# A change to a kernel

A Trainium2 kernel in raw Bass. Each change is traced through the code before it is run; then its result is given, and at the end why.

## The inputs

From the reference program:

~~~python
D_MODEL = 1024
BATCH = 1
SEQ = 512
DEPTH = 1
DEC_BATCH = 1
DEC_SEQ = 2048
PAST_LEN = 128
N_MEM = 256
BRANCH_W = 512
N_BRANCH = 3
EPS = 1e-6
GLA_HEADS = 4
GLA_DK = 64
GLA_DV = 128
GLA_RANK = 16
GLA_TAU = 16.0
GLA_CHUNK = 64
GLA_Q = GLA_HEADS * GLA_DK
GLA_V = GLA_HEADS * GLA_DV
DIFF_HEADS = 4
DIFF_HD = 64
DIFF_DV = 2 * DIFF_HD
DIFF_QK = DIFF_HEADS * 2 * DIFF_HD
DIFF_V = DIFF_HEADS * DIFF_DV
Q_BLOCK = 128
CROSS_HEADS = 4
CROSS_HD = 128
CROSS_Q = CROSS_HEADS * CROSS_HD
SPLITS = (GLA_Q, GLA_Q, GLA_V, 2 * GLA_RANK, BRANCH_W,
          DIFF_QK, DIFF_QK, DIFF_V, BRANCH_W,
          CROSS_Q, BRANCH_W, N_BRANCH * D_MODEL)
IN_COLS = GLA_Q * 2 + GLA_V + 2 * GLA_RANK + BRANCH_W + DIFF_QK * 2 + DIFF_V + BRANCH_W + CROSS_Q + BRANCH_W + N_BRANCH * D_MODEL
kernel_name = "hybrid_gla_diffattn_memxattn_encoder"
_drawn_inputs = setup_inputs
def setup_inputs(seed: int = 0) -> dict:
    key = jax.random.key(seed)
    ks = jax.random.split(key, 17)
    f32 = jnp.float32
    nrm = lambda k, s: jax.random.normal(k, s, f32)
    return {
        "x_prompt": nrm(ks[0], (BATCH, SEQ, D_MODEL)),
        "x_sample": nrm(ks[1], (DEC_BATCH, DEC_SEQ, D_MODEL)),
        "mem_prompt": nrm(ks[2], (BATCH, N_MEM, D_MODEL)),
        "mem_sample": nrm(ks[3], (DEC_BATCH, N_MEM, D_MODEL)),
        "norm_g": 1.0 + 0.02 * nrm(ks[4], (DEPTH, D_MODEL)),
        "w_in": nrm(ks[5], (DEPTH, D_MODEL, IN_COLS)) * D_MODEL ** -0.5,
        "gla_gate_w2": nrm(ks[6], (DEPTH, 2, GLA_RANK, GLA_Q)) * GLA_RANK ** -0.5,
        "gla_gate_b": 0.1 * nrm(ks[7], (DEPTH, 2, GLA_Q)),
        "gla_norm_g": 1.0 + 0.02 * nrm(ks[8], (DEPTH, GLA_DV)),
        "diff_lambda": 0.1 * nrm(ks[9], (DEPTH, 4, DIFF_HD)),
        "diff_norm_g": 1.0 + 0.02 * nrm(ks[10], (DEPTH, DIFF_DV)),
        "mem_norm_g": 1.0 + 0.02 * nrm(ks[11], (DEPTH, D_MODEL)),
        "w_mem_kv": nrm(ks[12], (DEPTH, D_MODEL, 2 * CROSS_Q)) * D_MODEL ** -0.5,
        "w_branch": nrm(ks[13], (DEPTH, N_BRANCH, BRANCH_W, D_MODEL)) * BRANCH_W ** -0.5,
        "w_out": nrm(ks[14], (DEPTH, D_MODEL, D_MODEL)) * D_MODEL ** -0.5,
        "final_norm_g": 1.0 + 0.02 * nrm(ks[15], (D_MODEL,)),
    }
def setup_inputs(seed=0):
    import zlib
    import numpy as np
    out = dict(_drawn_inputs(seed))
    spreads = {}
    factors = {'norm_g': 3.57,
     'gla_gate_b': 4.502,
     'gla_norm_g': 8.0,
     'diff_lambda': 8.0,
     'diff_norm_g': 8.0,
     'mem_norm_g': 8.0,
     'final_norm_g': 2.859}
    for name, (base, spread) in spreads.items():
        noise = np.random.default_rng([zlib.crc32(name.encode()), seed]).standard_normal(out[name].shape)
        drawn = base * np.exp(spread * noise) if base else spread * noise
        out[name] = __import__('jax').numpy.asarray(drawn.astype(out[name].dtype))
    for name, factor in factors.items():
        out[name] = (out[name] * factor).astype(out[name].dtype)
    return out
~~~

## The kernel

This version passes the check below. Parts that the changes do not touch are left out, as marked.

~~~python
import concourse.bass as bass
from concourse import mybir
from contextlib import ExitStack
import numpy as np
FP32 = mybir.dt.float32
FP32R = mybir.dt.float32r
I32 = mybir.dt.int32
ALU = mybir.AluOpType
ACT = mybir.ActivationFunctionType
AXX = mybir.AxisListType.X
P = 128
D = 1024
KT = D // P
SEQS = (512, 2048)
TOK = sum(SEQS)
N_MEM = 256
MEM = 2 * N_MEM
ROWS = TOK + MEM
CH = 512
# ... lines 20 to 23 left out
GV = 128
RANK = 16
TAU = 16.0
W = 512
N_FEAT = 16
GQ_BLOCK, GK_BLOCK, DQ_BLOCK, DK_BLOCK, CQ_BLOCK = 0, 2, 4, 8, 12
# ... lines 30 to 42 left out
class Mem:
# ... lines 44 to 46 left out
    def sb(self, name, shape, dtype=FP32, side="left"):
        return self.ctx.enter_context(self.nc.sbuf_tensor(f"{self.phase}_{name}", shape, dtype, side=side))
    def ps(self, name, shape):
        return self.ctx.enter_context(self.nc.psum_tensor(f"{self.phase}_{name}", shape, FP32))
    def sem(self, name):
        s = self.nc.alloc_semaphore(f"{self.phase}_{name}")
        self.allocated.append(s)
        return s
    def block(self, used, last=False):
        def clear():
            used.extend(self.allocated)
            if last:
                self.nc.clear_and_free_semaphores(used)
                used.clear()
                self.nc.all_engine_barrier()
        self.ctx.callback(clear)
        return self.ctx.enter_context(self.nc.Block())
    def sems(self, name, n):
        return [self.sem(f"{name}{i}") for i in range(n)]
def rows(ap, start, n):
    return ap[bass.ds(start, n), :]
def block3(ap, i):
    return ap[bass.ds(i, 1)].rearrange("o p k c -> p (o k) c")
class Early:
    RAW = 4
    def __init__(self, nc, ctx):
        m = Mem(nc, ctx, "early")
        self.raw = m.sb("raw", [P, self.RAW, KT, P])
        self.glr = m.sb("glr", [4 * RANK + 1, 2, P])
        self.decay_w = m.sb("decay_w", [4 * RANK + 1, 2 * H * GK])
        self.w_in = [m.sems(f"w_in_{which}", self.RAW) for which in ("forward", "backward")]
        self.glr_in = m.sems("glr_in", 2)
        self.decay_in = m.sem("decay_in")
        self.ones_ready = m.sem("ones_ready")
    def load_w(self, sp, which, w_zg, units):
        for u, (_, n) in enumerate(units[:self.RAW]):
            sp.dma_start(self.raw[:, u], w_zg[n]).then_inc(self.w_in[which][u], 16)
    def load_gates(self, sp, narrowT, w2):
        sp.dma_start(self.decay_w[:, :], w2).then_inc(self.decay_in, 16)
        for j in range(2):
# ... lines 87 to 97 stand in the diff
        self.table_in = m.sem("table_in")
# ... lines 99 to 109 stand in the diff
            rows_of = slice(HD * i, HD * (i + 1))
            for half in range(2):
                on = slice(HD * half, HD * (half + 1))
                sp.dma_start(self.q_high[on, b, i].bitcast(FP32), self.featT[DQ_BLOCK + h, rows_of, tok]).then_inc(self.q_in[b], 16)
                sp.dma_start(self.q_low[on, b, i].bitcast(FP32), self.featT_lo[h, rows_of, tok]).then_inc(self.q_in[b], 16)
    def load_near(self, sp):
        sp.dma_start(self.table[:, self.near], self.alibi[:, self.near]).then_inc(self.table_in, 16)
    def load_far(self, sp):
        sp.dma_start(self.table[:, :self.near.start], self.alibi[:, :self.near.start]).then_inc(self.table_in, 16)
        sp.dma_start(self.table[:, self.near.stop:], self.alibi[:, self.near.stop:]).then_inc(self.table_in, 16)
class Chain:
    def __init__(self, engine, semaphore, base=0):
        self.engine, self.semaphore, self.base, self.n = engine, semaphore, base, 0
    def __call__(self, instruction):
        self.n += 1
        instruction.then_inc(self.semaphore, 1)
        self.engine.wait_ge(self.semaphore, self.base + self.n)
RSQRT_STEPS = 11
def rsqrt(step, dve, out, v, tmp):
    step(dve.tensor_scalar(tmp.bitcast(I32), v.bitcast(I32), 1, None, ALU.logical_shift_right))
    step(dve.tensor_scalar(out.bitcast(I32), tmp.bitcast(I32), -1.0, float(0x5F3759DF), ALU.mult, ALU.add))
    for _ in range(3):
        step(dve.tensor_tensor(tmp, out, out, ALU.mult))
        step(dve.scalar_tensor_tensor(tmp, tmp, -0.5, v, ALU.mult, ALU.mult))
        step(dve.scalar_tensor_tensor(out, tmp, 1.5, out, ALU.add, ALU.mult))
def rsqrt_by_psum(step, dve, out, v, tmp):
    step(dve.tensor_scalar(tmp.bitcast(I32), v.bitcast(I32), 1, None, ALU.logical_shift_right))
    step(dve.tensor_scalar(out.bitcast(I32), tmp.bitcast(I32), -1.0, float(0x5F3759DF), ALU.mult, ALU.add))
    for _ in range(3):
        step(dve.scalar_tensor_tensor(tmp, v, -0.5, out, ALU.mult, ALU.mult))
        step(dve.tensor_tensor(tmp, tmp, out, ALU.mult))
        step(dve.scalar_tensor_tensor(out, tmp, 1.5, out, ALU.add, ALU.mult))
def product3(pe, out, a_hi, a_lo, b_hi, b_lo, first, last):
    pe.matmul(out, a_hi, b_hi, start=first, stop=False)
    pe.matmul(out, a_hi, b_lo, start=False, stop=False)
    return pe.matmul(out, a_lo, b_hi, start=False, stop=last)
def phase_project(nc, used, h, early, w_zg, w2, ident, x_all, gains, ident_dram, w_stream, w_narrow, w_values, w_mem, w_mem_values, hT_hi, hT_lo, featT, featT_lo, narrowT, values,
                  memkT, mem_v):
    with ExitStack() as ctx:
        m = Mem(nc, ctx, "proj")
        HD = 64
        BANKS, TT, COLS, SLOTS, OUTS, NC = 4, CH // P, W // P, 2, 3, TOK // CH
# ... lines 152 to 159 left out
        first_unit = [min(u for u, x in enumerate(units) if x[1] == c) for c in range(NC + 1)] + [len(units)]
# ... lines 161 to 165 left out
        stream_units = [u for u, x in enumerate(units) if x[0] == "stream"]
        stream_pieces = [n for n, x in enumerate(pieces) if x[0] == "stream"]
        piece_of = {u: n for u, n in zip(stream_units, stream_pieces)}
        order_of = {n: i for i, n in enumerate(stream_pieces)}
        split_at = {}
        for n, x in enumerate(pieces):
# ... lines 172 to 208 left out
        def in_parts(u):
            kind, c, i, _ = units[u]
            return kind == "stream" and c < MEMC and DQ_BLOCK <= i < CQ_BLOCK
        part_units = [u for u in range(len(units)) if in_parts(u)]
        narrow_units = [u for u, x in enumerate(units) if x[0] == "narrow"]
# ... lines 214 to 223 left out
        def split_into(n):
# ... lines 225 to 227 left out
            if kind == "values":
                cols = slice(col * P, (col + 1) * P)
                return wv_hi[:, i, :, cols], wv_lo[:, i, :, cols]
# ... lines 231 to 235 left out
        def _(sp):
# ... lines 237 to 259 left out
            for c in range(NC):
                for s in range(STREAM):
                    load_piece(RESIDENT + c * STREAM + s)
                    if s in (0, 1, 7, 8):
                        load_x((c + 1) * TT + (0, 1, 7, 8).index(s))
# ... lines 265 to 271 left out
        def _(act):
# ... lines 273 to 289 left out
            def store_h(c):
                cols = slice(c * CH, (c + 1) * CH)
                act.wait_ge(hi_ready, TT * (c + 1))
                act.dma_start(hT_hi[:, :, cols].rearrange("k p t -> p k t"), h_hi[:, c % 2].bitcast(FP32)).then_inc(h_stored[c % 2], 16)
                act.wait_ge(lo_ready, TT * (c + 1))
                act.dma_start(hT_lo[:, :, cols].rearrange("k p t -> p k t"), h_lo[:, c % 2].bitcast(FP32)).then_inc(h_stored[c % 2], 16)
            def store_low(u):
                _, c, i, _ = units[u]
                n = part_units.index(u)
                act.wait_ge(low_out, n + 1)
                act.dma_start(featT_lo[i - DQ_BLOCK, :, c * CH:(c + 1) * CH], out_lo[:, n % 2].bitcast(FP32)).then_inc(low_stored[n % 2], 16)
            def evacuate(u):
                kind, c, i, t = units[u]
                act.wait_ge(unit_done, u + 1)
                if u >= OUTS:
                    act.wait_ge(stored[u % OUTS], 16 * (u // OUTS))
                    if in_parts(u - OUTS):
                        act.wait_ge(low_out, part_units.index(u - OUTS) + 1)
                if in_parts(u):
                    scale = HD ** -0.5 / SLOPES[i - DQ_BLOCK] if i < DK_BLOCK else 1.0
                    act.activation(out[:, u % OUTS].bitcast(FP32R), acc[:, u % BANKS], ACT.Copy, scale=scale).then_inc(evacuated, 1)
                else:
                    filled = slice(0, 2 * NR if kind == "narrow" else P)
# ... lines 313 to 316 left out
                tok = slice(c * CH + t * P, c * CH + (t + 1) * P)
                cols = slice(c * CH, (c + 1) * CH)
                if kind == "narrow":
                    dst = narrowT[:, cols]
                elif kind == "values":
                    dst = mem_v[t * P:(t + 1) * P, :] if c == MEMC else values[i][tok, :]
                else:
                    dst = memkT[i] if c == MEMC else featT[i, :, cols]
# ... lines 325 to 338 left out
            for u, (kind, c, i, t) in enumerate(units):
# ... lines 340 to 360 left out
        def _(dve):
# ... lines 362 to 375 left out
            def low(n):
                c, t = divmod(n, TT)
                dve.wait_ge(hi_ready, n + 1)
                for j in range(2):
                    half = slice(4 * j, 4 * j + 4)
# ... lines 381 to 391 left out
            def low_part(u):
                i, n = units[u][2], part_units.index(u)
                scale = HD ** -0.5 / SLOPES[i - DQ_BLOCK] if i < DK_BLOCK else 1.0
# ... lines 395 to 400 left out
            low(0)
            norm(1)
            for n in range(1, TT):
                if n + 1 < TT:
                    norm(n + 1)
                low(n)
            for u, (kind, c, i, t) in enumerate(units):
# ... lines 408 to 415 left out
                if c < NC and 0 <= j < TT and r == 3:
                    low((c + 1) * TT + j)
# ... lines 418 to 427 left out
        def _(pe):
# ... lines 429 to 435 left out
            def first_product():
                tok = slice(0, P)
                pe.wait_ge(hi_ready, 1)
                for half in range(2):
                    cols = slice(half * CH // 2, (half + 1) * CH // 2)
                    pe.wait_ge(hi_resident, (half + 1) * COLS // 2)
                    for k in range(KT):
                        pe.matmul(acc[:, 0, cols], h_hi[:, 0, k, tok], wv_hi[:, 0, k, cols], start=half == 0 and k == 0, stop=False)
# ... lines 444 to 450 left out
            def product(u):
                kind, c, i, t = units[u]
                b = c % 2
                if u >= BANKS:
                    pe.wait_ge(evacuated, u - BANKS + 1)
                    if in_parts(u - BANKS):
                        pe.wait_ge(low_out, part_units.index(u - BANKS) + 1)
# ... lines 458 to 476 left out
                for k in range(KT):
                    if kind == "values":
                        tok = slice(t * P, (t + 1) * P)
# ... lines 480 to 487 left out
            for u, (kind, c, i, t) in enumerate(units):
# ... lines 489 to 500 left out
def gla_matrices():
    sums = np.zeros((2, P, 2, P), np.float32)
# ... lines 503 to 505 left out
    for n, half in enumerate(LEVELS):
        block, odd = x // half, (x // half) % 2 == 1
        pairs[0, n] = odd & (s // half == block - 1)
    sums[1] = sums[0, ::-1, :, ::-1]
    pairs[1] = pairs[0, :, ::-1, ::-1]
    picked = np.zeros((P, 2, len(LEVELS), P // 2), np.int32)
    for d in range(2):
        for n, half in enumerate(LEVELS):
# ... lines 514 to 516 left out
    half = LEVELS[n]
# ... lines 518 to 520 left out
class Dense:
    RAW, WEIGHTS, OUTS, PER = Early.RAW, 3, 2, 3 * KT
    def __init__(self, m, h, early, which, held, hT_hi, hT_lo, w_zg, zg, units, targets, silu, banks):
        self.dram = hT_hi, hT_lo, w_zg, zg
# ... lines 525 to 528 left out
        self.first_of = [min(u for u, (c, _) in enumerate(units) if c == chunk) for chunk in self.chunks] + [len(units)]
# ... lines 530 to 545 left out
    def place(self, u):
        c, n = self.units[u]
        return c, n, self.chunks.index(c)
    def load_h(self, sp, index):
        hT_hi, hT_lo, _, _ = self.dram
        c, b = self.chunks[index], index % self.buffers
        cols = slice(c * CH, (c + 1) * CH)
        if index >= self.buffers:
            sp.wait_ge(self.unit_done, self.first_of[index - self.buffers + 1])
        for k in range(KT):
            sp.dma_start(self.h_hi[:, b, k].bitcast(FP32), hT_hi[k][:, cols]).then_inc(self.h_in[b], 16)
            sp.dma_start(self.h_lo[:, b, k].bitcast(FP32), hT_lo[k][:, cols]).then_inc(self.h_in[b], 16)
    def load_w(self, sp, u):
# ... lines 559 to 561 left out
        sp.dma_start(self.raw[:, u % self.RAW], self.dram[2][self.place(u)[1]]).then_inc(self.w_in[u % self.RAW], 16)
    def store(self, sp, u):
        c, n, _ = self.place(u)
        sp.wait_ge(self.evacuated, u + 1)
        sp.dma_start(self.dram[3][n, :, c * CH:(c + 1) * CH], self.out[:, u % self.OUTS]).then_inc(self.out_stored[u % self.OUTS], 16)
    def begin_transfers(self, sp):
        for index in range(self.held, self.buffers):
            self.load_h(sp, index)
    def transfers(self, sp, slot):
        for u in self.ended[slot]:
            self.load_w(sp, u + self.RAW)
            self.store(sp, u)
            if u + 1 in self.first_of:
                index = self.first_of.index(u + 1) - 1 + self.buffers
                if index < len(self.chunks):
                    self.load_h(sp, index)
# ... lines 578 to 606 left out
    def low(self, pool, u):
# ... lines 608 to 612 left out
    def products_until(self, pe, count):
        high = 2 * KT
        while self.emitted < count:
            u, i = divmod(self.emitted, self.PER)
            if u:
                k, part = divmod(i, 3)
            else:
                k, part = divmod(i, 2) if i < high else (i - high, 2)
            c, n, index = self.place(u)
            s, b = u % self.WEIGHTS, index % self.buffers
            if i == 0:
# ... lines 624 to 629 left out
                if u in self.first_of and index >= self.held:
                    loads = sum(i % self.buffers == b for i in range(self.held, index + 1))
# ... lines 632 to 634 left out
            a = (self.w_hi, self.w_hi, self.w_lo)[part][:, s, k]
            x = (self.h_hi, self.h_lo, self.h_hi)[part][:, b, k]
# ... lines 637 to 640 left out
def spread_over(total, shares, repeats):
    shares = shares * repeats
    return [total * sum(shares[:i + 1]) // sum(shares) for i in range(len(shares))]
def phase_gla_forward(nc, used, h, early, ident, featT, narrowT, w2, v_dram, sums_dram, picked_dram, diag_dram,
                      o_dram, qb_dram, kb_dram, decb_dram, hT_hi, hT_lo, w_zg, zg):
    with ExitStack() as ctx:
        m = Mem(nc, ctx, "glaf")
        S, PAIRS, NL = 2, H // 2, len(LEVELS)
# ... lines 649 to 665 left out
        sums = m.sb("sums", [P, 2, 2 * P], FP32R)
# ... lines 667 to 708 left out
        def group_of(j):
            return sum(j >= first for first in FIRSTS) - 1
        def head_rows(h):
            return slice(GK * (h % 2), GK * (h % 2 + 1))
# ... lines 713 to 717 left out
        def _(sp):
            def load_tile(j):
                b, tok = j % S, slice(j * P, (j + 1) * P)
                if j >= S:
                    sp.wait_ge(delta_done, j - S + 1)
                sp.dma_start(qk[:, b], featT[0:4, :, tok].rearrange("n p t -> p n t")).then_inc(qk_in[b], 16)
# ... lines 724 to 743 left out
        def _(pool):
            for u in range(dense.count):
                dense.low(pool, u)
        @block.tensor
        def _(pe):
            def levels(j, d, first, last):
                pe.wait_ge(picked_done, j * PK + 1 + d * NL + first)
                for n in range(first, last):
# ... lines 752 to 775 left out
            for j in range(N):
# ... lines 777 to 781 left out
                for d in range(2):
                    for a in range(PAIRS):
                        for n, half in enumerate((L_hi, L_lo)):
# ... lines 785 to 812 left out
                for a in range(PAIRS):
                    cols = slice(a * GV, (a + 1) * GV)
                    for h in (2 * a, 2 * a + 1):
                        pe.matmul(o_ps[:, h % 2, cols], att[:, h % 2, a], v[:, b, h], start=True, stop=False)
                    for h in (2 * a, 2 * a + 1):
                        r = head_rows(h)
                        done = pe.matmul(o_ps[:, h % 2, cols], Q[r, 0, a, INTER - 1], state[r, a], start=False, stop=True)
# ... lines 820 to 826 left out
        def _(act):
# ... lines 828 to 837 left out
            def ends(j, d):
# ... lines 839 to 846 left out
                for y, kind in enumerate((LAST, INTER)):
# ... lines 848 to 864 left out
            for j in range(N):
                b, slot, tok = j % S, j * PER, slice(j * P, (j + 1) * P)
# ... lines 867 to 905 left out
        def _(dve):
# ... lines 907 to 918 left out
            def spans(j, d):
# ... lines 920 to 922 left out
                for n, half in enumerate(LEVELS):
# ... lines 924 to 981 left out
def phase_gla_backward(nc, used, h, early, ahead, ident, v_dram, o_dram, qb_dram, kb_dram, decb_dram, gain_dram, item_hi, item_lo, hT_hi, hT_lo, w_zg, zg):
    with ExitStack() as ctx:
        m = Mem(nc, ctx, "glab")
        S, L, PAIRS = 2, 3, H // 2
# ... lines 986 to 1025 left out
        def group_of(n):
            return sum(n >= first for first in FIRSTS) - 1
        def head_rows(h):
            return slice(GK * (h % 2), GK * (h % 2 + 1))
        @block.sync
        def _(sp):
            def load_tile(n):
                b, tok = n % L, slice(order[n] * P, (order[n] + 1) * P)
# ... lines 1034 to 1042 left out
            def load_z(n):
                if n >= S:
                    sp.wait_ge(gated, n - S + 1)
                tok = slice(order[n] * P, (order[n] + 1) * P)
                sp.dma_start(z[:, n % S], zg[0:H, :, tok].rearrange("h p t -> p h t")).then_inc(z_in[n % S], 16)
            def store(n):
                b, tok = n % S, slice(order[n] * P, (order[n] + 1) * P)
                sp.wait_ge(out_ready, n + 1)
                for half, dram in ((out_hi, item_hi), (out_lo, item_lo)):
                    sp.dma_start(dram[0:H, :, tok].rearrange("h p t -> p h t"), half[:, b].bitcast(FP32)).then_inc(stored[b], 16)
# ... lines 1053 to 1056 left out
            for n in range(N):
# ... lines 1058 to 1065 left out
                if n == N // 2:
                    ahead.load_q(sp, 0, 0, slice(0, CH))
                if n == N // 2 + 2:
                    ahead.load_k(sp, 0, 0, slice(0, CH), 0)
                if n == N // 2 + 4:
                    ahead.load_near(sp)
# ... lines 1072 to 1077 left out
        def _(pool):
            for u in range(dense.count):
                dense.low(pool, u)
# ... lines 1081 to 1166 left out
        def _(act):
            dense.high(act, 0)
            act.preload_act_table(ACT.Sigmoid)
            def sigmoid(n):
                b = n % S
                act.wait_ge(z_in[b], 16 * (n // S + 1))
                if n >= S:
                    act.wait_ge(z_silu, n - S + 1)
                act.activation(sig[:, b].rearrange("p h t -> p (h t)"), z[:, b].rearrange("p h t -> p (h t)"), ACT.Sigmoid).then_inc(z_sig, 1)
            def take(n):
                b = n % S
                act.wait_ge(gated, n + 1)
                if n >= S:
                    act.wait_ge(stored[b], 32 * (n // S))
                act.activation(out_hi[:, b].rearrange("p h t -> p (h t)"), prod[:, b].rearrange("p h t -> p (h t)"), ACT.Copy).then_inc(out_high, 1)
            for u in range(1, dense.WEIGHTS):
                dense.high(act, u)
            for n in range(N):
                dense.copies(act, 2 * n - 1)
                dense.copies(act, 2 * n)
                sigmoid(n)
                if n:
                    take(n - 1)
            dense.copies(act, 2 * N - 1)
            take(N - 1)
def phase_diff(nc, used, ahead, front, ident, v_dram, lambda_dram, gain_dram, zg, item_hi, item_lo):
    with ExitStack() as ctx:
        m = Mem(nc, ctx, "diff")
        HD, G, LAG, TMAX, KC, SLOTS = 64, 4, 5, max(SEQS), 512, 3
        WIDE, PARTS = 2 * KC, 2
        heads = [(sum(SEQS[:g]), T, h) for g, T in enumerate(SEQS) for h in range(H)]
        groups = [(n, first + c * CH) for n, (first, T, h) in enumerate(heads) for c in range(T // CH)]
        first_group = [min(i for i, (n, _) in enumerate(groups) if n == head) for head in range(len(heads))] + [len(groups)]
        NG = len(groups)
        TURNS = NG * G
        units = [heads[n][1] // KC for n, _ in groups]
        chunks_before = [G * sum(units[:i]) for i in range(NG + 1)]
# ... lines 1204 to 1211 stand in the diff
        a = m.sb("a", [P, 2, G, TMAX])
        aT = m.sb("aT", [P, 2, G * P])
        outT = m.sb("outT", [P, G * P])
        sq = m.sb("sq", [P, G * P])
        diag = m.sb("diag", [P, G, P])
        y = m.sb("y", [P, G * P])
        z = m.sb("z", [P, 2, G * P])
        out_hi, out_lo = (m.sb(f"out_{s}", [P, 2, G * P], FP32R) for s in ("hi", "lo"))
        ones = m.sb("ones", [P, P])
        gain = m.sb("gain", [P, 1])
        lam_in = m.sb("lam_in", [P, 2, 2, HD])
        lam_products = m.sb("lam_products", [P, 2, HD])
        lam = m.sb("lam", [P, 6])
        mx = m.sb("mx", [P, SLOTS, 2, TMAX // WIDE])
        neg_max = m.sb("neg_max", [P, SLOTS, 2])
        sums = m.sb("sums", [P, 4, G, 2])
        inverse = m.sb("inverse", [P, SLOTS])
        ratio = m.sb("ratio", [P, SLOTS])
        stat = m.sb("stat", [P, 4, G])
        s_ps = m.ps("s_ps", [P, 2, PARTS, KC])
        t_ps = m.ps("t_ps", [P, 2, G * P])
        oT_ps = m.ps("oT_ps", [P, G * P])
        n_ps = m.ps("n_ps", [P, G * P])
        lam_sem, gain_in = (m.sem(n) for n in ("lam_sem", "gain_in"))
        k_in, q_in, table_in = ahead.k_in, ahead.q_in, ahead.table_in
        m.allocated += ahead.semaphores
        v_in = m.sems("v_in", 2)
        ones_ready = m.sem("ones_ready")
        lam_steps = m.sem("lam_steps")
        lam_exp = m.sem("lam_exp")
        scores_done = m.sem("scores_done")
        biased = m.sem("biased")
        max_steps = m.sem("max_steps")
        p_ready = m.sem("p_ready")
        ratio_steps = m.sem("ratio_steps")
        near_done = m.sem("near_done")
        far_scaled = m.sem("far_scaled")
# ... lines 1249 to 1259 left out
        y_ready = m.sem("y_ready")
        gated = m.sem("gated")
        gain_ready = m.sem("gain_ready")
        out_high = m.sem("out_high")
        out_ready = m.sem("out_ready")
        stored = m.sems("stored", 2)
        block = m.block(used, last=True)
        NORM_STEPS = 2 + RSQRT_STEPS
        class Turn:
            def __init__(self, t):
                self.n, self.live = t, t < TURNS
                self.g = t // G
                self.slot, self.j = t % SLOTS, t % G
                if self.live:
                    self.head, self.t0 = groups[self.g]
                    self.first, self.T, self.h = heads[self.head]
                    self.tile = (self.t0 - self.first) // P + self.j
                    self.units = score_units(self.T)
                    self.c0 = scores_before[self.g] + self.j * self.units
                    self.width = min(self.T, WIDE)
                    self.opens_group = self.j == 0
                    self.opens_head = self.opens_group and self.g == first_group[self.head]
        class Old:
            def __init__(self, t):
                self.g, self.quarter = (t - LAG) // G, (t - LAG) % G
                self.head = groups[self.g][0]
                self.nk = heads[self.head][1] // P
                self.units = units[self.g]
                self.k0 = chunks_before[self.g] + self.quarter * self.units
        def old_of(t):
            return Old(t) if LAG <= t < TURNS + LAG else None
        def closing(t):
            g = (t - LAG) // G - 1
            return g if (t - LAG) % G == 0 and 0 <= g < NG else None
        LAST = TURNS + LAG + 1
        @block.sync
        def _(sp):
# ... lines 1297 to 1307 stand in the diff
                if g >= 2:
                    sp.wait_ge(scores_done, scores_before[g - 1])
                ahead.load_q(sp, b, h, slice(t0, t0 + CH))
            def load_v(head):
                first, T, h = heads[head]
                b = head % 2
                if head >= 2:
                    sp.wait_ge(values_done, chunks_before[first_group[head - 1]])
                sp.dma_start(v[:, b, 0:T // P], v_dram[first:first + T, h * P:(h + 1) * P].rearrange("(n p) v -> p n v", p=P)).then_inc(v_in[b], 16)
            def load_z(g):
                head, t0 = groups[g]
                if g >= 2:
                    sp.wait_ge(gated, g - 1)
                sp.dma_start(z[:, g % 2], zg[H + heads[head][2], :, t0:t0 + CH]).then_inc(z_in[g % 2], 16)
            def store(g):
                head, t0 = groups[g]
                sp.wait_ge(out_ready, g + 1)
                for half, dram in ((out_hi, item_hi), (out_lo, item_lo)):
                    sp.dma_start(dram[H + heads[head][2], :, t0:t0 + CH], half[:, g % 2].bitcast(FP32)).then_inc(stored[g % 2], 16)
            sp.dma_start(lam_in[:, :, :, :], lambda_dram).then_inc(lam_sem, 16)
            load_k(1)
# ... lines 1329 to 1336 stand in the diff
            for g in range(NG):
                head = groups[g][0]
                if g >= 1 and g + 1 < NG:
                    load_q(g + 1)
                if g >= 3:
                    store(g - 3)
                    load_z(g - 1)
                for n in range(1, len(heads)):
                    if g == first_group[n - 1] + (n > 1):
                        load_v(n)
                if g + 1 == first_group[head + 1]:
                    for n in range(KS, len(keys)):
                        if keys[n][0] == head + 1:
                            load_k(n)
            load_z(NG - 1)
            sp.wait_ge(near_done, TURNS)
            sp.wait_ge(far_done, TURNS)
            front.load(sp)
            for g in range(NG - 3, NG):
                store(g)
            for b in range(2):
                sp.wait_ge(stored[b], NG // 2 * 32)
        @block.gpsimd
        def _(pool):
            pool.memset(ones[:, :], 1.0).then_inc(ones_ready, 1)
            def far(o):
                half = slice(o.T // 2, o.T)
                pool.wait_ge(ratio_steps, 2 * o.n + 2)
                pool.tensor_scalar(p[:, o.slot, 1, half], p[:, o.slot, 1, half], ratio[:, o.slot:o.slot + 1], None, ALU.mult).then_inc(far_scaled, 1)
                if o.g >= 2:
                    pool.wait_ge(turned, chunks_before[o.g - 1])
                pool.wait_ge(far_scaled, o.n + 1)
                pool.tensor_tensor(a[:, o.g % 2, o.j, half], p[:, o.slot, 1, half], p[:, o.slot, 0, half], ALU.add).then_inc(far_done, 1)
            def low_output(g):
                pool.wait_ge(out_high, g + 1)
                pool.tensor_tensor(out_lo[:, g % 2], y[:, :], out_hi[:, g % 2], ALU.subtract).then_inc(out_ready, 1)
            for t in range(LAST + 2):
                n = Turn(t)
                g = closing(t)
                if g is not None:
                    pool.wait_ge(norm_steps, (g + 1) * NORM_STEPS)
                    pool.wait_ge(spread, g)
                    pool.tensor_tensor(diag[:, :, :], ident[:, :].unsqueeze(1).broadcast_to([P, G, P]),
                                       stat[:, 2].unsqueeze(2).broadcast_to([P, G, P]), ALU.mult).then_inc(diag_ready, 1)
                if 1 <= t <= TURNS:
                    far(Turn(t - 1))
                if closing(t - 2) is not None:
                    low_output(closing(t - 2))
        @block.tensor
        def _(pe):
            def scores(n, c):
                unit, b = n.c0 + c, n.g % 2
                wide, i = divmod(c, 2)
                if n.opens_group and c == 0:
                    pe.wait_ge(q_in[b], 128 * (n.g // 2 + 1))
                if unit >= 2:
# ... lines 1393 to 1407 stand in the diff
                kt = o.quarter * o.units + c
                if o.quarter == 0 and c == 0:
                    pe.wait_ge(near_done, G * (o.g + 1))
                if 2 * kt >= o.nk - 1:
                    pe.wait_ge(far_done, G * (o.g + 1))
                if unit >= 2:
                    pe.wait_ge(aT_ready, unit - 1)
                for j in range(G):
                    done = pe.transpose(t_ps[:, unit % 2, j * P:(j + 1) * P], a[:, o.g % 2, j, kt * P:(kt + 1) * P], ident[:, :])
                done.then_inc(turned, 1)
            def values(o, c):
                unit = o.k0 + c
                kt = o.quarter * o.units + c
                if kt == 0:
                    if o.g == first_group[o.head]:
                        pe.wait_ge(v_in[o.head % 2], (o.head // 2 + 1) * 16)
                    pe.wait_ge(outT_ready, o.g)
                pe.wait_ge(aT_ready, unit + 1)
                pe.matmul(oT_ps[:, :], v[:, o.head % 2, kt], aT[:, unit % 2], start=kt == 0, stop=kt == o.nk - 1).then_inc(values_done, 1)
            def sum_squares(g):
                if g == 0:
                    pe.wait_ge(ones_ready, 1)
                pe.wait_ge(sq_ready, g + 1)
                pe.wait_ge(y_ready, g)
                for j in range(G):
                    done = pe.matmul(n_ps[:, j:j + 1], sq[:, j * P:(j + 1) * P], ones[:, 0:1], start=True, stop=True)
                done.then_inc(squares_summed, 1)
            def spread_scale(g):
                pe.wait_ge(diag_ready, g + 1)
                pe.matmul(n_ps[:, :], ones[:, :], diag[:, :, :].rearrange("p g c -> p (g c)"), start=True, stop=True).then_inc(spread, 1)
            for t in range(LAST + 1):
                n, o, g = Turn(t), old_of(t), closing(t)
                ku = o.units if o else 0
                nu = n.units if n.live else 0
                opens = ku and o.quarter == 0
                if opens:
                    for c in range(min(2, nu)):
# ... lines 1445 to 1462 left out
        def _(act):
# ... lines 1464 to 1472 left out
            def exponentials(o, i):
# ... lines 1474 to 1476 left out
                act.activation(p[:, o.slot, i, 0:o.T], p[:, o.slot, i, 0:o.T], ACT.Exp, bias=neg_max[:, o.slot, i:i + 1],
# ... lines 1478 to 1508 left out
        def _(dve):
# ... lines 1510 to 1517 left out
            def bias_max(n, c):
                if n.n == 0 and c == 0:
                    dve.wait_ge(table_in, 16)
                if n.opens_head and n.j == 0 and c == 0 and n.T == TMAX:
# ... lines 1522 to 1525 left out
                dve.wait_ge(scores_done, n.c0 + c + 1)
                wide, i = divmod(c, 2)
                start = TMAX - P - n.tile * P + wide * WIDE
                dve.tensor_tensor_reduce(out=p[:, n.slot, i, wide * WIDE:wide * WIDE + n.width],
                                         in0=s_ps[:, i].rearrange("p a c -> p (a c)")[:, 0:n.width],
                                         in1=table[:, start:start + n.width], scale=1.0, scalar=-3.0e38, op0=ALU.add, op1=ALU.max,
                                         accum_out=mx[:, n.slot, i, wide:wide + 1]).then_inc(biased, 1)
# ... lines 1533 to 1539 left out
            def combine(o):
                near = slice(0, o.T // 2)
# ... lines 1542 to 1592 left out
class Front:
    def __init__(self, nc, ctx, featT, kT_dram, v_dram, zg):
# ... lines 1595 to 1601 left out
        self.featT, self.kT_dram, self.v_dram, self.zg = featT, kT_dram, v_dram, zg
    def load_q(self, sp, c):
        sp.dma_start(self.q[:, c % 2], self.featT[CQ_BLOCK:CQ_BLOCK + H, :, c * CH:(c + 1) * CH].rearrange("h p t -> p h t")).then_inc(self.q_in[c % 2], 16)
    def load_z(self, sp, c):
        sp.dma_start(self.z[:, c % 2], self.zg[2 * H:3 * H, :, c * CH:(c + 1) * CH].rearrange("h p t -> p h t")).then_inc(self.z_in[c % 2], 16)
    def load_memory(self, sp, g):
        rows_of = slice(g * N_MEM, (g + 1) * N_MEM)
# ... lines 1609 to 1616 left out
def phase_cross(nc, used, front, ident, items, item_hi, item_lo):
    with ExitStack() as ctx:
        m = Mem(nc, ctx, "cross")
        HD, MT, SLOTS, LAG = P, N_MEM // P, 4, 3
        SCALE = HD ** -0.5
# ... lines 1622 to 1630 left out
        s_ps = m.ps("s_ps", [P, 2, H, N_MEM])
        t_ps = m.ps("t_ps", [P, MT, H * P])
        o_ps = m.ps("o_ps", [P, 2, CH])
        scores_done = m.sem("scores_done")
# ... lines 1635 to 1649 left out
        def _(sp):
            def store(c):
                for h in range(H):
                    sp.wait_ge(out_ready, c * H + h + 1)
                    for half, dram in ((out_hi, item_hi), (out_lo, item_lo)):
                        sp.dma_start(dram[2 * H + h, :, c * CH:(c + 1) * CH], half[:, c % 2, h].bitcast(FP32)).then_inc(stored[c % 2], 16)
            items.load_w(sp)
            items.load(sp, 0, 2 * H)
            for c in range(2, NC):
                sp.wait_ge(scores_done, TT * (c - 1))
# ... lines 1660 to 1671 left out
        def _(pe):
            def scores(n):
# ... lines 1674 to 1680 left out
                for h in range(H):
                    done = pe.matmul(s_ps[:, n % 2, h], q[:, c % 2, h, t * P:(t + 1) * P], kT[:, sequence(n), h], start=True, stop=True)
                done.then_inc(scores_done, 1)
# ... lines 1684 to 1691 left out
            def values(c):
# ... lines 1693 to 1695 left out
                for h in range(H):
# ... lines 1697 to 1699 left out
                    for k in range(MT):
                        done = pe.matmul(o_ps[:, unit % 2], v[:, sequence(c * TT), k, h * HD:(h + 1) * HD], pT[:, c % 2, k, h], start=k == 0, stop=k == MT - 1)
# ... lines 1702 to 1710 left out
        def _(act):
            act.preload_act_table(ACT.Exp)
            def exponentials(n):
# ... lines 1714 to 1718 left out
                for h in range(H):
                    done = act.activation(p[:, n % SLOTS, h], s_ps[:, n % 2, h], ACT.Exp, bias=neg_max[:, n % 2, h:h + 1], scale=SCALE,
# ... lines 1721 to 1745 left out
        def _(dve):
            def maximum(n):
                dve.wait_ge(scores_done, n + 1)
# ... lines 1749 to 1751 left out
                step(dve.tensor_reduce(top[:, n % 2], s_ps[:, n % 2], AXX, ALU.max))
# ... lines 1753 to 1777 left out
            for n in range(N + LAG + 1):
# ... lines 1779 to 1786 left out
                if 0 <= n - N // 2 < items.SPLIT:
                    items.low(dve, n - N // 2)
# ... lines 1789 to 1793 left out
class Items:
    RAW, SLOTS, SPLIT = 4, 4, 3
    def __init__(self, nc, ctx, item_hi, item_lo, w_br):
        m = Mem(nc, ctx, "items")
        self.raw = m.sb("raw", [P, self.RAW, W // P, P], side="right")
        self.w_in = m.sems("w_in", self.RAW)
        self.w_hi, self.w_lo = (m.sb(f"w_{s}", [P, self.SLOTS, W // P, P], FP32R, side="right") for s in ("hi", "lo"))
        self.hi_split, self.lo_split = m.sem("hi_split"), m.sem("lo_split")
        self.w_br = w_br
        self.hi, self.lo = (m.sb(f"br_{s}", [P, 3 * H, CH], FP32R, side="right") for s in ("hi", "lo"))
        self.arrived = m.sems("arrived", 3 * H)
        self.dram = item_hi, item_lo
# ... lines 1806 to 1811 left out
    def low(self, dve, u):
# ... lines 1813 to 1815 left out
    def load(self, sp, first, last):
        for n in range(first, last):
            for half, dram in zip((self.hi, self.lo), self.dram):
                sp.dma_start(half[:, n].bitcast(FP32), dram[n, :, 0:CH]).then_inc(self.arrived[n], 16)
def phase_merge(nc, used, items, x_all, zg, item_hi, item_lo, w_br, w_o, final_gain, y):
    with ExitStack() as ctx:
# ... lines 1822 to 1865 left out
        def _(sp):
            def load_item(c, n):
                cols = slice(c * CH, (c + 1) * CH)
                sp.wait_ge(unit_done, c * PER - NB + n // WT + 1)
                sp.dma_start(br_hi[:, n].bitcast(FP32), item_hi[n, :, cols]).then_inc(item_in[n], 16)
                sp.dma_start(br_lo[:, n].bitcast(FP32), item_lo[n, :, cols]).then_inc(item_in[n], 16)
# ... lines 1872 to 1980 left out
        def _(pe):
# ... lines 1982 to 1993 left out
            def outputs(c):
                if c == 0:
                    pe.wait_ge(wo_low, KT)
                for t in range(TT):
                    n = c * TT + t
                    tok = slice(t * P, (t + 1) * P)
                    if n >= 2:
                        pe.wait_ge(squared, n - 1)
                    for d in range(KT):
                        if t == 0:
                            pe.wait_ge(me_ready, c * KT + d + 1)
                        for half in range(NH):
                            cols = slice(half * CH, (half + 1) * CH)
                            done = product3(pe, y_ps[:, t % 2, cols], me_hi[:, d, tok], me_lo[:, d, tok], wo_hi[:, d, cols], wo_lo[:, d, cols],
# ... lines 2008 to 2014 left out
        def _(dve):
# ... lines 2016 to 2045 left out
            for c in range(NC):
                for r in range(PER):
# ... lines 2048 to 2051 left out
                    if u + AHEAD < UNITS:
                        items.low(dve, u + AHEAD)
# ... lines 2054 to 2065 left out
def build(nc, x_all, gains, w_stream, w_glr, w_values, w_mem, w_mem_values, w2, gla_sums, gla_picked, gla_diag,
# ... lines 2067 to 2070 left out
    featT_lo = scratch("featT_lo", 2 * H, P, TOK)
    featT, glrT = scratch("featT", N_FEAT, P, TOK), scratch("glrT", 4 * RANK, TOK)
# ... lines 2073 to 2078 left out
    with ExitStack() as ctx:
# ... lines 2080 to 2082 left out
        with ExitStack() as ahead_ctx:
            with ExitStack() as gla_ctx:
# ... lines 2085 to 2087 left out
                phase_project(nc, used, h, early, w_zg, w2, ident_tile, x_all, gains, ident, w_stream, w_glr, w_values, w_mem, w_mem_values, hT_hi, hT_lo,
                              featT, featT_lo, glrT, [gla_v, diff_v], memkT, mem_v)
                phase_gla_forward(nc, used, h, early, ident_tile, featT, glrT, w2, gla_v, gla_sums, gla_picked, gla_diag, gla_o, qb, kb, decb,
                                  hT_hi, hT_lo, w_zg, zg)
                ahead = Ahead(nc, ahead_ctx, featT, featT_lo, alibi)
                phase_gla_backward(nc, used, h, early, ahead, ident_tile, gla_v, gla_o, qb, kb, decb, gla_gain, item_hi, item_lo, hT_hi, hT_lo, w_zg, zg)
            front = Front(nc, front_ctx, featT, memkT, mem_v, zg)
            phase_diff(nc, used, ahead, front, ident_tile, diff_v, lambdas, diff_gain, zg, item_hi, item_lo)
        Mem(nc, ctx, "right").sb("margin", [P, 352], side="right")
# ... lines 2097 to 2109 left out
def layout(x_prompt, x_sample, mem_prompt, mem_sample, norm_g, w_in, gla_gate_w2, gla_gate_b, gla_norm_g,
           diff_lambda, diff_norm_g, mem_norm_g, w_mem_kv, w_branch, w_out, final_norm_g):
    w, at = w_in[0], OFFSETS
    w2 = np.zeros((4 * RANK + 1, 2, H * GK), w.dtype)
    for d in range(2):
        for part in range(2):
            w2[(2 * part + d) * RANK:(2 * part + d + 1) * RANK, d] = gla_gate_w2[0, d]
        w2[4 * RANK, d] = gla_gate_b[0, d]
    sums, picked = gla_matrices()
# ... lines 2119 to 2153 left out
~~~

## The check

Each version is built for the chip and then run in the instruction-level simulator with its race detector on. The run must end, and the outputs must be finite and agree with the reference within bounds. A version can fail by a data race, a semaphore race, a deadlock, NaN or inf, wrong values, a read of memory that it has not written, or a refusal by the build. The simulator fills memory that was never written with NaN and refuses most reads of bytes that still belong to an earlier tile.

## Change 1, to the kernel above

~~~diff
--- before.py
+++ after.py
@@ -87,11 +87,11 @@
             sp.dma_start(self.glr[0:4 * RANK, j], narrowT[0:4 * RANK, j * P:(j + 1) * P]).then_inc(self.glr_in[j], 16)
 class Ahead:
     HD, KC, TMAX = 64, 512, max(SEQS)
-    KS = TMAX // KC
+    KS = 2
     def __init__(self, nc, ctx, featT, featT_lo, alibi_dram):
         m = Mem(nc, ctx, "ahead")
         self.table = m.sb("table", [P, 2 * self.TMAX - P], side="right")
-        self.k = m.sb("k", [P, self.KS, 2, self.KC], FP32R, side="right")
+        self.k = m.sb("k", [P, self.KS, 2, 2, self.KC], FP32R, side="right")
         self.q_high = m.sb("q_high", [P, 2, 2, CH], FP32R, side="right")
         self.q_low = m.sb("q_low", [P, 2, 2, CH], FP32R, side="right")
         self.k_in, self.q_in = m.sems("k_in", self.KS), m.sems("q_in", 2)
@@ -99,11 +99,11 @@
         self.semaphores = m.allocated
         self.featT, self.featT_lo, self.alibi = featT, featT_lo, alibi_dram[:, ALIBI_MID - (self.TMAX - P):ALIBI_MID + self.TMAX]
         self.near = slice(self.TMAX - SEQS[0], self.TMAX - P + SEQS[0])
-    def load_k(self, sp, s, h, cols, c):
+    def load_k(self, sp, s, h, cols, part):
         HD = self.HD
         for i in range(2):
-            for half, dram, first_block in ((c % 2, self.featT, DK_BLOCK), (1 - c % 2, self.featT_lo, DK_BLOCK - DQ_BLOCK)):
-                sp.dma_start(self.k[HD * half:HD * (half + 1), s, i].bitcast(FP32), dram[first_block + h, HD * i:HD * (i + 1), cols]).then_inc(self.k_in[s], 16)
+            for low, dram, first_block in ((0, self.featT, DK_BLOCK), (1, self.featT_lo, DK_BLOCK - DQ_BLOCK)):
+                sp.dma_start(self.k[HD * part:HD * (part + 1), s, low, i].bitcast(FP32), dram[first_block + h, HD * i:HD * (i + 1), cols]).then_inc(self.k_in[s], 16)
     def load_q(self, sp, b, h, tok):
         HD = self.HD
         for i in range(2):
@@ -1204,8 +1204,12 @@
         def score_units(T):
             return 2 * -(-T // WIDE)
         scores_before = [G * sum(score_units(heads[n][1]) for n, _ in groups[:i]) for i in range(NG + 1)]
-        KS = TMAX // KC
-        keys = [(n, c) for n, (_, T, _) in enumerate(heads) for c in range(T // KC)]
+        KS = ahead.KS
+        keys = [(n, c) for n, (_, T, _) in enumerate(heads) for c in range(-(-T // WIDE))]
+        def chunks_of(head):
+            return min(heads[head][1], WIDE) // KC
+        def loads_until(n):
+            return 4 * sum(chunks_of(head) for head, _ in keys[n % KS:n + 1:KS])
         k, q_high, q_low, table = ahead.k, ahead.q_high, ahead.q_low, ahead.table
         p = front.p
         v = m.sb("v", [P, 2, TMAX // P, P])
@@ -1297,11 +1301,13 @@
             def load_k(n):
                 head, c = keys[n]
                 first, T, h = heads[head]
-                s, cols = n % KS, slice(first + c * KC, first + (c + 1) * KC)
+                s = n % KS
                 if n >= KS:
                     old, oc = keys[n - KS]
-                    sp.wait_ge(scores_done, scores_before[first_group[old + 1]] - score_units(heads[old][1]) + 2 * (oc // PARTS) + 2)
-                ahead.load_k(sp, s, h, cols, c)
+                    sp.wait_ge(scores_done, scores_before[first_group[old + 1]] - score_units(heads[old][1]) + 2 * oc + 2)
+                for part in range(chunks_of(head)):
+                    start = first + c * WIDE + part * KC
+                    ahead.load_k(sp, s, h, slice(start, start + KC), part)
             def load_q(g):
                 head, t0 = groups[g]
                 b, h = g % 2, heads[head][2]
@@ -1329,8 +1335,6 @@
             load_q(1)
             load_v(0)
             sp.dma_start(gain[:, :], gain_dram).then_inc(gain_in, 16)
-            load_k(2)
-            load_k(3)
             ahead.load_far(sp)
             load_z(0)
             load_z(1)
@@ -1393,15 +1397,13 @@
                     pe.wait_ge(biased, unit - 1)
                 cols = slice(n.j * P, (n.j + 1) * P)
                 parts = range(n.width // KC)
-                for part in parts:
-                    key = keys.index((n.head, wide * PARTS + part))
-                    if n.opens_head and i == 0:
-                        pe.wait_ge(k_in[key % KS], 64 * (key // KS + 1))
-                    pe.matmul(s_ps[:, i, part], q_high[:, b, i, cols], k[:, key % KS, i], start=True, stop=False)
-                for part in parts:
-                    key = keys.index((n.head, wide * PARTS + part))
-                    on = slice(HD * part, HD * (part + 1))
-                    done = pe.matmul(s_ps[:, i, part], q_low[on, b, i, cols], k[on, key % KS, i], start=False, stop=True)
+                key = keys.index((n.head, wide))
+                if n.opens_head and i == 0:
+                    pe.wait_ge(k_in[key % KS], 16 * loads_until(key))
+                for step, (queries_of, low) in enumerate(((q_high, 0), (q_high, 1), (q_low, 0))):
+                    for part in parts:
+                        on = slice(HD * part, HD * (part + 1))
+                        done = pe.matmul(s_ps[:, i, part], queries_of[on, b, i, cols], k[on, key % KS, low, i], start=step == 0, stop=step == 2)
                 done.then_inc(scores_done, 1)
             def transposes(o, c):
                 unit = o.k0 + c
~~~

### Trace

1. Hunks in order.
- `Ahead.KS` goes from 4 to 2. `k` becomes `[P, 2, 2, 2, 512]`, and `k_in` has 2 semaphores.
- `load_k`: both the high and low parts go to partitions `HD*part..`, with a new index `low`. Each call still issues 4 DMAs on `k_in[s]`.
- `keys` now counts wide units of 1024. `chunks_of` and `loads_until` are new.
- The sync `load_k(n)` has a new wait value on `scores_done` and loops over `part`.
- The prologue loses `load_k(2)` and `load_k(3)`.
- `scores` has a new wait on `k_in` and three 64-row matmuls per part into `s_ps[:, i, part]`.

2. Space. The old `k` held 4·2·512·4 = 16384 B per partition, and the new one holds 2·2·2·512·4 = 16384 B. The total is unchanged.

3. Key numbering. Heads 0-3 have T=512 and one key each, keys 0..3. Heads 4-7 have T=2048 and two keys each: (4,0)=4, (4,1)=5, up to (7,1)=11. The slot is n%2, so each long head uses slot 0 for wide 0 and slot 1 for wide 1. `chunks_of` is 1 for short heads and 2 for long heads.

4. Is every key loaded? Key 0 comes from the backward phase, `ahead.load_k(sp, 0, 0, slice(0, CH), 0)`, whose last argument now means part 0: four DMAs to partitions 0-63 of slot 0. Key 1 comes from `load_k(1)`. The loop runs `for n in range(KS, len(keys)): if keys[n][0] == head + 1` at the last group of each head.
- `first_group` = [0,1,2,3,4,8,12,16,20].
- g=0 looks for head 1 among n≥2 and finds none, since key 1 is already loaded.
- g=1 loads key 2, g=2 key 3, g=3 keys 4 and 5, g=7 keys 6 and 7, g=11 keys 8 and 9, g=15 keys 10 and 11.
The two removed calls carried no waits under KS=4, and the loop now covers them.

5. Counts on `k_in`. `16 * loads_until(key)` gives:
- Slot 0: key 0 → 64, key 2 → 128, key 4 → 16·4·(1+1+2) = 256, key 6 → 384, key 10 → 640.
- Slot 1: key 1 → 64, key 3 → 128, key 5 → 256, key 11 → 640.
These equal the DMAs issued, 4 per part. Could a later key's increments fill an earlier wait? A later load into the slot is issued only after a `scores_done` value that follows the PE's earlier wait on that slot (step 6), so each waited value is the full total in flight. The wait sits at `opens_head and i == 0`, reached at c=0 (wide 0) and c=2 (wide 1), before the first read of each key.

6. Overwriting a slot. `score_units` is 2 for short heads and 4 for long heads. `scores_before` = 0, 8, 16, 24, 32, then +16 per group.
- Key 2 (old key 0): `scores_before[1] - 2 + 0 + 2` = 8, all of head 0.
- Key 3: 16. Key 4: 24. Key 5 (old head 3): 32.
- Key 6 (old (4,0)): `scores_before[8]` = 96, and 96-4+2 = 94. Head 4's last turn has units 92..95, of which 92 and 93 read wide 0, so 94 covers them.
- Key 7: 96-4+4 = 96. Key 11: head 6 ends at 224, and the wait is 224.
The skill's TensorE page states that matmuls complete in program order, so the increment on `done` covers the unit's earlier matmuls. Key 4 also writes partitions 64-127 of slot 0, never touched before; the same wait precedes it.

7. A cycle through the sync queue? The new waits are 8 at g=1, 16 at g=2, and 24 and 32 at g=3.
- At g=1, `load_q(2)` already waits for `scores_before[1]` = 8, so key 2 adds nothing. At g=2 `load_q(3)` waits 16.
- At g=3, `load_q(4)` waits 24, then `store(0)`, `load_z(2)`, key 4, key 5.
- The wait for 32 needs head 3's scores (turns 12-15), which need key 3 and q(3), both issued at g=2.
- Value products in those turns cover groups up to (15-5)//4 = 2 and need v(2). `load_v(2)` is issued at `first_group[1] + 1` = 2, and `load_v(3)` at g=3 ahead of the keys.
- `store(0)` needs `out_ready` 1: `closing(t)` = 0 at t=9, with the low output at t=11. Turns up to 11 need key 2, issued at g=1.
- Group 1's output at t=15 needs `z` slot 1, loaded in the prologue. Reuse of the out slot by group 2 needs `store(0)`, issued before the key waits.
The passing code had waits of 94 and 96 at g=7 as well: old key (4,3) gave 96-4+2·1+2 = 96. No cycle appears in the printed lines.

8. Values and unwritten bytes. For short heads `parts` = {0}, so only partitions 0-63 of `k` are read, and these are written for both `low` values and both `i`. `load_q` writes the same rows to both partition halves of `q_high` and `q_low`, so `on` picks valid queries. The sum is q_hi·k_hi + q_hi·k_lo + q_lo·k_hi, the same three terms as before: the old full-height matmul gave the first two. Part `p` holds columns `first + c*WIDE + p*KC`, which match `s_ps[:, i, part]` as flattened in `bias_max`.

9. PSUM. `s_ps` is `[P, 2, 2, 512]` fp32, so each `(i, part)` is one 2 KiB bank. `start=step == 0` is set on the first matmul to each bank, and the two open groups lie in different banks, so neither clears the other's bits.
Do two row tiles write one bank? The skill's PSUM page warns that writes from different row tiles into one bank collide. Part 0 uses rows 0-63 and only bank `(i,0)`; part 1 uses rows 64-127 and only bank `(i,1)`. The old mix of a 128-row and a 64-row write in one bank is gone. Neighbouring transposes and value matmuls write `t_ps`, `oT_ps` and `n_ps`, which are other banks. Reuse against DVE is closed by `pe.wait_ge(biased, unit - 1)`, which covers unit-2, the previous user of `s_ps[:, i]`.

10. Operand legality. `queries_of[on, ...]` and `k[on, ...]` start on the same partition, 0 or 64, both in SBUF as FP32R, and the output is 128 partitions by 512 columns. That meets the tile-position rule of the skill's TensorE page. The DMAs copy fp32 through a bitcast, so no cast is asked of the sync queue. The order of calls in the PE main loop is left out.

11. Weighing. No certain fault was found. The riskiest new access is the reload of slot 0 and slot 1 by keys 2-5 while short heads are still being scored, which `sp.wait_ge(scores_done, ... + 2 * oc + 2)` closes with values 8, 16, 24 and 32. On the read side the wait `16 * loads_until(key)` closes it. A deadlock at the g=3 wait remains possible only through unprinted lines. The version should pass.

Verdict before the run: it passes the check (chance of passing: 88 in 100).

### Result

The version passed the check. It also gave the right result on a Trainium2 chip.

## Why change 1 passed

A near version failed with a data race:

~~~text
PsumBankConflict: PSUM bank conflict (core 0): PE WRITE(diff_s_ps) and the earlier PE WRITE(diff_s_ps) both use PSUM bank 0, partitions 0-31, and nothing orders them: the earlier instruction is PE instruction #9613 and engine PE is only synchronized with PE instructions through #9612. PSUM collision: two Tensor Engine matmuls from different row tiles (stationary operands at SBUF partitions 0 and 64, tiling mode 64x128) write the same PSUM bank quadrant (partitions 0-127 and 0-127) without ordering. The PE array runs different row tiles of one tiling mode concurrently; on trn2 this is NRT error 1004 (PSUM_COLLISION) at 4 or more fp32 columns per matmul and silently wrong sums at 1-2 columns.
[cut]
~~~

From that version to this one (the hunks that bear on the fault; 3 others are left out):

~~~diff
--- before.py
+++ after.py
@@ -88,9 +88,9 @@
 class Ahead:
     HD, KC, TMAX = 64, 512, max(SEQS)
-    KS = TMAX // KC
+    KS = 2
     def __init__(self, nc, ctx, featT, featT_lo, alibi_dram):
         m = Mem(nc, ctx, "ahead")
         self.table = m.sb("table", [P, 2 * self.TMAX - P], side="right")
-        self.k = m.sb("k", [P, self.KS, 2, self.KC], FP32R, side="right")
+        self.k = m.sb("k", [P, self.KS, 2, 2, self.KC], FP32R, side="right")
         self.q_high = m.sb("q_high", [P, 2, 2, CH], FP32R, side="right")
         self.q_low = m.sb("q_low", [P, 2, 2, CH], FP32R, side="right")
@@ -100,9 +100,9 @@
         self.featT, self.featT_lo, self.alibi = featT, featT_lo, alibi_dram[:, ALIBI_MID - (self.TMAX - P):ALIBI_MID + self.TMAX]
         self.near = slice(self.TMAX - SEQS[0], self.TMAX - P + SEQS[0])
-    def load_k(self, sp, s, h, cols, c):
+    def load_k(self, sp, s, h, cols, part):
         HD = self.HD
         for i in range(2):
-            for half, dram, first_block in ((c % 2, self.featT, DK_BLOCK), (1 - c % 2, self.featT_lo, DK_BLOCK - DQ_BLOCK)):
-                sp.dma_start(self.k[HD * half:HD * (half + 1), s, i].bitcast(FP32), dram[first_block + h, HD * i:HD * (i + 1), cols]).then_inc(self.k_in[s], 16)
+            for low, dram, first_block in ((0, self.featT, DK_BLOCK), (1, self.featT_lo, DK_BLOCK - DQ_BLOCK)):
+                sp.dma_start(self.k[HD * part:HD * (part + 1), s, low, i].bitcast(FP32), dram[first_block + h, HD * i:HD * (i + 1), cols]).then_inc(self.k_in[s], 16)
     def load_q(self, sp, b, h, tok):
         HD = self.HD
@@ -1394,14 +1398,11 @@
                 cols = slice(n.j * P, (n.j + 1) * P)
                 parts = range(n.width // KC)
+                key = keys.index((n.head, wide))
                 if n.opens_head and i == 0:
+                    pe.wait_ge(k_in[key % KS], 16 * loads_until(key))
+                for step, (queries_of, low) in enumerate(((q_high, 0), (q_high, 1), (q_low, 0))):
                     for part in parts:
-                        key = keys.index((n.head, wide * PARTS + part))
-                        pe.wait_ge(k_in[key % KS], 64 * (key // KS + 1))
-                for pair, (queries_of, low_keys) in enumerate(((q_high, False), (q_high, True), (q_low, False))):
-                    for part in parts:
-                        key = keys.index((n.head, wide * PARTS + part))
-                        half = (part + low_keys) % 2
-                        on = slice(HD * half, HD * (half + 1))
-                        done = pe.matmul(s_ps[:, i, part], queries_of[on, b, i, cols], k[on, key % KS, i], start=pair == 0, stop=pair == 2)
+                        on = slice(HD * part, HD * (part + 1))
+                        done = pe.matmul(s_ps[:, i, part], queries_of[on, b, i, cols], k[on, key % KS, low, i], start=step == 0, stop=step == 2)
                 done.then_inc(scores_done, 1)
             def transposes(o, c):
~~~

The change replaces the 128-row matmul with 64-row matmuls, so the deciding rule concerns row tiles. The message states it: two row tiles of one tiling mode may not write one bank quadrant unordered.

`s_ps[:, i, part]` is 512 fp32 columns, one bank. The line `on = slice(HD * part, HD * (part + 1))` ties the row tile to the bank. All three steps into part 0 use partitions 0-63, and all three into part 1 use partitions 64-127. The new layout allows this, because `load_k` writes both halves to `self.k[HD * part:HD * (part + 1), s, low, i]`, with `low` on the free axis.

The near version kept the low keys on the other partition half and used `half = (part + low_keys) % 2`. Part 0 then wrote its bank from partitions 0, 64 and 0 in turn, with no wait between them. This matches "stationary operands at SBUF partitions 0 and 64, tiling mode 64x128". The pair is likely `pair` 0 and `pair` 1 of part 0.

The kernel before the change mixed a 128-row and a 64-row write in one bank. It had only one 64-row tile per bank, which is likely what protected it. The near version on a chip: not run.

The trace in hindsight. Step 9 decided it: each bank `(i, part)` is written from a single row tile. Step 7 erred in calling the waits of 24 and 32 at g=3 new. The kernel before the change loaded its keys 4 to 7 at g=3 with `scores_done` waits of 8, 16, 24 and 32, so the wait that step 11 doubted already stood in passing code. The other steps hold.

Step 11 ranked the slot reloads as the riskiest access, while the near version failed on the row-tile pairing that step 9 had closed.

Step 7 rested partly on left-out lines: the PE main loop and the waits for `z` and the out slots. Step 10 noted the same gap. The finished run settles the deadlock doubt at the g=3 waits of 24 and 32, and the accepted build settles the operand legality of step 10.

To carry over. When a full-height matmul is split into 64-row matmuls that accumulate in one PSUM bank, list the start partition of the stationary operand for every write to that bank. Writes of one tiling mode to one bank quadrant must share a row tile or have a wait or an explicit drain between them.
